# A change to a kernel

A Trainium2 kernel in raw Bass. Each change is traced through the code before it is run; then its result is given, and at the end why.

## The inputs

From the reference program:

~~~python
D_MODEL = 1024
BATCH = 1
SEQ = 256
DEPTH = 2
DEC_BATCH = 8
DEC_SEQ = 4
PAST_LEN = 256
PAGE_SIZE = 128
HEAD_DIM = 64
H_A = 8
H_B = 8
KV_B = 2
G_B = H_B // KV_B
H_IDX = 8
D_IDX = 64
MOBA_BLOCK = 256
MOBA_TOPK = 3
DSA_TOPK = 256
NUM_BUCKETS = 32
MAX_DISTANCE = 128
D_CONV = D_MODEL
CONV_W = 3
N_GROUPS = 4
EXPERTS_PER_GROUP = 8
N_EXPERTS = N_GROUPS * EXPERTS_PER_GROUP
EXPERT_TOPK = 2
D_EXPERT = D_MODEL // 2
EXPERT_ROWS = 128
MOBA_Q_CHUNK = 32
DSA_Q_CHUNK = 128
LN_EPS = 1e-5
N_ATTN_LAYERS = (DEPTH + 1) // 2
N_CONV_LAYERS = DEPTH // 2
ATTN_COLS = (H_A * HEAD_DIM, H_A * HEAD_DIM, H_A * HEAD_DIM,
             H_B * HEAD_DIM, KV_B * HEAD_DIM, KV_B * HEAD_DIM,
             H_IDX * D_IDX, D_IDX, H_IDX)
ATTN_SPLITS = tuple(int(s) for s in np.cumsum(ATTN_COLS)[:-1])
ATTN_IN = sum(ATTN_COLS)
ATTN_OUT = (H_A + H_B) * HEAD_DIM
kernel_name = 'hybrid_moba_dsa_shortconv_hmoe_step'
F32 = jnp.float32
~~~

The reference program's inputs, by name, type and shape:

~~~text
x_prompt: float32 [1, 256, 1024]
x_sample: float32 [8, 4, 1024]
cache_k_a: float32 [1, 20, 128, 8, 64]
cache_v_a: float32 [1, 20, 128, 8, 64]
cache_k_b: float32 [1, 20, 128, 2, 64]
cache_v_b: float32 [1, 20, 128, 2, 64]
cache_k_idx: float32 [1, 20, 128, 64]
state_conv: float32 [1, 8, 2, 1024]
page_table: int32 [8, 2]
rel_bias: float32 [32, 16]
w_attn_in: float32 [1, 1024, 2888]
w_attn_out: float32 [1, 1024, 1024]
w_conv_in: float32 [1, 1024, 3072]
conv_w: float32 [1, 3, 1024]
w_conv_out: float32 [1, 1024, 1024]
w_router_group: float32 [2, 1024, 4]
b_router_group: float32 [2, 4]
w_router_expert: float32 [2, 1024, 32]
b_router_expert: float32 [2, 32]
w_exp_gate: float32 [2, 32, 1024, 512]
w_exp_up: float32 [2, 32, 1024, 512]
w_exp_down: float32 [2, 32, 512, 1024]
ln_g: float32 [2, 2, 1024]
ln_b: float32 [2, 2, 1024]
~~~

## The kernel

This version passes the check below. Parts that the changes do not touch are left out, as marked.

~~~python
import math
from contextlib import ExitStack
import numpy as np
import concourse.bass as bass
from concourse import mybir
F32 = mybir.dt.float32
I32 = mybir.dt.int32
U32 = mybir.dt.uint32
ALU = mybir.AluOpType
ACT = mybir.ActivationFunctionType
AX = mybir.AxisListType
D = 1024
DC = D // 128
SEQ = 256
DEC_B, DEC_T = 8, 4
NS = DEC_B * DEC_T
NTOK = SEQ + NS
TILES = [(0, 128), (128, 128), (256, NS)]
STEPS = (0, 2, 1)
DEPTH = 2
ALPHA = (2 * DEPTH) ** 0.25
# ... lines 22 to 35 left out
NE, NG, EPG, FE = 32, 4, 8, 512
FC = FE // 128
CAP = 64
# ... lines 39 to 41 left out
TABLE_W = 388
# ... lines 43 to 54 left out
C_END = C_OH + TABLE_W
def constants():
# ... lines 57 to 70 left out
    dist = DIST0 - np.arange(TABLE_W)
# ... lines 72 to 75 left out
    for k in range(TABLE_W):
# ... lines 77 to 84 left out
def build_in(nc, t, ctx):
    def sem(name):
        return ctx.enter_context(nc.semaphore(name))
    TOTAL = 53200
    mem = ctx.enter_context(nc.sbuf_tensor("mem", [128, TOTAL], F32))
    def region(lo, hi):
        at = [lo]
        def take(*dims):
# ... lines 93 to 95 left out
            assert at[0] <= hi, (lo, hi, at[0])
# ... lines 97 to 102 left out
    SLOT = 3 * DC * FE
# ... lines 104 to 107 left out
    X = common(3, D)
    XT = common(DC, NTOK)
    LNP = common(2, D)
    WR = common(DEPTH, DC, NG + NE)
    RBI = common(DEPTH, NG + NE)
    SLOTI, SLOTM, SLOTQ, TOKI, IDXC, FLAG = common(6), common(6), common(6), common(3), common(1), common(2)
    TOKF, IDXG = common(3), common(2)
# ... lines 115 to 117 left out
    HOT, HOTK, LG, PEN, RANKT = common(3, NE), common(6, NE), common(NG + NE), common(NG), common(2, NE)
# ... lines 119 to 125 left out
    WD = [s[:, 8192:12288].rearrange("p (c n) -> p c n", c=FC) for s in slots]
    slot0 = region(S0, S0 + SLOT)
    WOUT, V, KTOK = slot0(DC, D), slot0(3, 648), slot0(3, 704)
# ... lines 129 to 135 left out
    KRAW = [sample(N_PAGES, 704) for _ in range(2)]
    KTB = [sample(6, NK_S) for _ in range(2)]
    over_bm = region(S0 + 2 * SLOT + 19 * NTOK, TOTAL)
    VRAW = [sample(N_PAGES, 640) for _ in range(2)] + [over_bm(N_PAGES, 640) for _ in range(4)] + [a[:, :, 0:640] for a in KRAW]
    KRAW.append(over_bm(N_PAGES, 704))
    OM = region(S0 + SLOT + 2 * N_PAGES * 704, S0 + 2 * SLOT)(2, 2, 512)
    QAS, QBS, QIS, PT = sample(4, DEC_B, 32), sample(DEC_B, 32), sample(DEC_B, 32), sample(4, 3, 128)
    RIS = [sample(NK_S) for _ in range(2)]
    work = region(WORK, S0)
    PTB, SELM, ACC, RELU = work(2, 2, 128), work(2, 256), work(2, 256), work(4, 256)
    SBIAS, SMASK, PS4, SCS = work(2, NK_S), work(NK_S), work(4, NK_S), work(NK_S + PADS_S)
    AC = work(C_END - C_STAY)
    TAB, RB = work(TABLE_W), work(17)
    MX, SUM, RIN = work(32), work(32), work(32)
# ... lines 150 to 161 stand in the diff
    ULT = region(S0 + SLOT + 8192, TOTAL)(D)
    cv = region(WORK, S0)
    ZT, UB, HSB, CB = cv(DC, NTOK), cv(2, SEQ + 2 + DEC_B * 6), cv(2, NTOK), cv(2, NTOK)
    behind_yg = region(WORK + 4 * D, S0)
    SCW, SCT, UL = behind_yg(D), behind_yg(DC, 19), behind_yg(DC, 18)
    bank = [ctx.enter_context(nc.psum_tensor(f"bank{i}", [128, 512], F32)) for i in range(8)]
    table_d = nc.dram_tensor("bias_table", [128, 17, TABLE_W], F32).ap()
    xrows_d = [nc.dram_tensor(f"x_rows{i}", [NTOK, D], F32).ap() for i in range(DEPTH)]
    slot_tok_d = [nc.dram_tensor(f"slot_token{i}", [SLOTS, 1], I32).ap() for i in range(DEPTH)]
    yslot_d = [nc.dram_tensor(f"slot_out{i}", [NE * CAP, D], F32).ap() for i in range(DEPTH)]
    ymore_d = [nc.dram_tensor(f"slot_more{i}", [SLOTS - NE * CAP, D], F32).ap() for i in range(DEPTH)]
# ... lines 173 to 179 stand in the diff
    idx_psum, idx_relu, idx_acc, sel_ready, comb_ready = (sem(n) for n in ("idx_psum", "idx_relu", "idx_acc", "sel_ready", "comb_ready"))
    att_S, att_scored, att_exp, att_p, att_T, att_Tevac, att_O, att_Oevac = (
        sem("att_" + n) for n in ("S", "scored", "exp", "p", "T", "Tevac", "O", "Oevac"))
    ld_k = [sem(f"ld_k{k}") for k in range(3)]
    ld_v, ld_v_pool = sem("ld_v"), sem("ld_v_pool")
    kt_psum, kt_evac, k_new, q_zero, q_cut, smp_S, smp_Sevac, smp_relu = (
        sem(n) for n in ("kt_psum", "kt_evac", "k_new", "q_zero", "q_cut", "smp_S", "smp_Sevac", "smp_relu"))
    w_psum, w_mat, sc_psum, sc_mask, rep_psum = (sem(n) for n in ("w_psum", "w_mat", "sc_psum", "sc_mask", "rep_psum"))
    smp_scored, smp_exp, smp_p, smp_T, smp_Tevac, smp_O, smp_cut, smp_yT, smp_y = (
        sem("smp_" + n) for n in ("scored", "exp", "p", "T", "Tevac", "O", "cut", "yT", "y"))
    op_psum, ln_stat, ln_rstd, ln_done = (sem(n) for n in ("op_psum", "ln_stat", "ln_rstd", "ln_done"))
    ro_psum, ro_top, ro_exp, ro_hot, ro_rank, ro_slot = (sem("ro_" + n) for n in ("psum", "top", "exp", "hot", "rank", "slot"))
    st_x, zero_set, st_zero = (sem(n) for n in ("st_x", "zero_set", "st_zero"))
    ld_wg = [sem(f"ld_wg{k}") for k in range(3)]
    ld_wu = [sem(f"ld_wu{k}") for k in range(3)]
    ld_wd = [sem(f"ld_wd{k}") for k in range(3)]
# ... lines 196 to 202 stand in the diff
    cv_in_T, cv_in, cv_psum, cv_h, cv_u, cv_z, cv_lT, cv_lsb = (
        sem("cv_" + n) for n in ("in_T", "in", "psum", "h", "u", "z", "lT", "lsb"))
    more = [{n: sem(f"more{i}_{n}") for n in ("scat", "w", "tok", "gath", "T", "Tevac", "gu", "silu", "h", "hT", "hTe", "dn", "y", "st", "more")} for i in range(DEPTH)]
    def linker(eng, own):
        n = [0]
        def link(ins):
            n[0] += 1
            ins.then_inc(own, 1)
            eng.wait_ge(own, n[0])
        return link
    def wait(eng, s, value):
        if isinstance(value, int) and value <= 0:
            return
        eng.wait_ge(s, value)
    def number(i, u):
        return 6 * i + u
    ORDER = [(2, 1, 0), (0, 2, 1)]
    def slot_of(layer, u):
        return ORDER[layer][u % 3]
# ... lines 222 to 229 stand in the diff
        return 16 * (layer * (NPAIR // 2) + q // 2 + 1)
    def ygath_count(layer, j):
        return 16 * (layer * (2 if j % 4 < 2 else 1) + j // 4 + 1)
    AHEAD, NP, NSB, SELECT = 2, 5, 4, 2
    S_BANKS = (0, 1, 6, 7)
    pages = "l p t h d -> (l p) t (h d)"
    k_caches = [(t["cache_k_a"].rearrange(pages), 0, 512), (t["cache_k_b"].rearrange(pages), 512, 128),
                (t["cache_k_idx"].rearrange("l p t d -> (l p) t d"), 640, 64)]
    v_caches = [(t["cache_v_a"].rearrange(pages), 0, 512), (t["cache_v_b"].rearrange(pages), 512, 128)]
    n_phys = k_caches[0][0].shape[0]
    def load_batch(eng, b, caches, buf, done):
        for pg in range(N_PAGES):
            page = eng.value_load(PGT[0:1, b * N_PAGES + pg:b * N_PAGES + pg + 1].bitcast(I32), min_val=0, max_val=n_phys - 1)
            for cache, lo, n in caches:
                eng.dma_start(buf[:, pg, lo:lo + n], cache[page]).then_inc(done, 16)
# ... lines 245 to 249 left out
    def _(sp):
# ... lines 251 to 255 left out
        for k, (lo, n) in enumerate(W_BLOCKS):
            if k >= 3:
                sp.wait_ge(proj_psum, PROJ_END[k - 3])
            sp.dma_start(WIN[k % 3][:, :, 0:n], w_in[:, :, lo:lo + n]).then_inc(ld_win[k % 3], 16)
        sp.dma_start(WOUT, t["w_attn_out"][0].rearrange("(c p) n -> p c n", p=128)).then_inc(ld_wout, 16)
        def load_ln(k):
            sp.dma_start(LNP[:, 0, :], t["ln_g"][k // 2, k % 2].partition_broadcast(128)).then_inc(ld_ln, 16)
            sp.dma_start(LNP[:, 1, :], t["ln_b"][k // 2, k % 2].partition_broadcast(128)).then_inc(ld_ln, 16)
# ... lines 264 to 277 left out
        for b in range(DEC_B):
            wait(sp, kt_psum, 3 * (b - 2))
# ... lines 280 to 288 left out
        def load_expert(layer, i, u, free=None):
            e, k = number(i, u), slot_of(layer, u)
            if free is not None:
                wait(sp, gu_psum, free)
            sp.dma_start(WG[k], t["w_exp_gate"][layer, e].rearrange("(p c) f -> p c f", c=DC)).then_inc(ld_wg[k], 16)
            sp.dma_start(WU[k], t["w_exp_up"][layer, e].rearrange("(p c) f -> p c f", c=DC)).then_inc(ld_wu[k], 16)
            if free is not None:
                wait(sp, dn_psum, free)
            sp.dma_start(WD[k], t["w_exp_down"][layer, e].rearrange("(c p) n -> p c n", p=128)).then_inc(ld_wd[k], 16)
        def experts(layer):
            base = NE * layer
# ... lines 300 to 302 left out
            for e in range(3, NE):
                load_expert(layer, e // 6, e % 6, base + e - 2)
            s = more[layer]
            full = sp.value_load(FLAG[0:1, layer:layer + 1].bitcast(I32), min_val=0, max_val=1)
            with sp.If(full > 0):
                sp.wait_ge(dn_psum, base + NE)
# ... lines 309 to 325 left out
        def load_conv(half, parts=range(3)):
            for part in parts:
                lo = part * D + half * 512
                sp.dma_start(WC[3 * half + part], w_cv[:, :, lo:lo + 512]).then_inc(ld_wc[half], 16)
        sp.wait_ge(gu_psum, NE - 2)
# ... lines 331 to 340 left out
        load_expert(1, 0, 0)
        sp.wait_ge(cv_psum, 24)
        load_expert(1, 0, 1)
        sp.wait_ge(cv_lsb, 1)
        sp.dma_start(t["new_conv_prompt"].rearrange("l b t d -> (l b t) d"), ULT[0:2, :]).then_inc(st_out, 16)
        sp.dma_start(t["new_conv_sample"].rearrange("l b t d -> (l b t) d"), ULT[2:18, :]).then_inc(st_out, 16)
        sp.wait_ge(st_out, 32)
        sp.wait_ge(op_psum, 6)
        experts(1)
        for j, i in enumerate(STEPS):
            lo, n = TILES[i]
            sp.wait_ge(ln_done, 9 + j + 1)
            out = t["y_prompt"][0, lo:lo + n] if n == 128 else t["y_sample"].rearrange("b t d -> (b t) d")
            sp.dma_start(out, X[0:n, i, :]).then_inc(st_out, 16)
# ... lines 355 to 361 stand in the diff
        nc.gpsimd.iota(TOKI.bitcast(I32), pattern=[[128, 3]], base=0, channel_multiplier=1).then_inc(zero_set, 1)
        pool.wait_ge(zero_set, 3)
# ... lines 364 to 369 stand in the diff
            n = 128 * (qt + 1)
            if u == 0:
                pool.wait_ge(ld_bias, 16 * 10)
            pool.wait_ge(sel_ready, qt + 1)
            wait(pool, att_scored, 2 * HA + u - 3)
            nc.gpsimd.tensor_tensor(COMB[:, u % 4, 0:n], BM[:, h, 256 - n:256] if qt == 0 else BM[:, h, 0:n],
                                    SELM[:, qt, 0:n], ALU.add).then_inc(comb_ready, 1)
        for b in range(DEC_B):
            lo = SEQ + DEC_T * b
            wait(pool, smp_S, b - 1)
            nc.gpsimd.tensor_copy(KTB[b % 2][:, 0:4, PAST:NK_S], QKVT[:, KA:KA + 4, lo:lo + DEC_T])
            nc.gpsimd.tensor_copy(KTB[b % 2][:, 4, PAST:NK_S], QKVT[:, KB, lo:lo + DEC_T])
            nc.gpsimd.tensor_copy(KTB[b % 2][0:64, 5, PAST:NK_S], QKVT[0:64, KI, lo:lo + DEC_T]).then_inc(k_new, 1)
            if b == 1:
# ... lines 384 to 392 left out
        def experts(layer):
            base = NE * layer
# ... lines 395 to 399 left out
            for q in range(NPAIR):
                Q = NPAIR * layer + q
                pool.wait_ge(ix_ready, Q + 1)
                wait(pool, xg_T, Q - 1)
# ... lines 404 to 410 left out
            pool.wait_ge(st_zero, 16 * DEPTH)
            with pool.If(full > 0):
# ... lines 413 to 416 left out
                            in_=TOKI[0:n, i:i + 1].bitcast(I32), in_offset=None).then_inc(s["scat"], 16)
                pool.wait_ge(s["scat"], 96)
                with pool.Fori(1, PASSES) as r:
                    with pool.Fori(0, NE) as e:
                        n = (r - 1) * NE + e
                        pool.wait_ge(s["T"], n)
                        pool.dma_start(IDXC[0:CAP, 0:1].bitcast(I32), slot_tok_d[layer][bass.ds((r * NE + e) * CAP, CAP)]).then_inc(s["tok"], 16)
                        pool.wait_ge(s["tok"], 16 * (n + 1))
                        pool.sem_inc(pool_passed, 1)
                        pool.indirect_dma_start(
                            out=XG[0:CAP, :], out_offset=None, in_=xrows_d[layer],
                            in_offset=bass.IndirectOffsetOnAxis(ap=IDXC[0:CAP, 0:1].bitcast(I32), axis=0),
                            bounds_check=NTOK - 1, oob_is_err=False).then_inc(s["gath"], 16)
# ... lines 430 to 437 stand in the diff
                if j >= 4:
                    pool.wait_ge(y_used, 6 * layer + j - 3)
                with pool.If(full > 0):
                    pool.indirect_dma_start(
                        out=YG[0:n, j % 4, :], out_offset=None, in_=ymore_d[layer],
                        in_offset=bass.IndirectOffsetOnAxis(ap=SLOTM[0:n, col:col + 1].bitcast(I32), axis=0),
                        bounds_check=SLOTS - NE * CAP - 1, oob_is_err=False).then_inc(s["more"], 16)
                    pool.wait_ge(s["more"], 16 * (j + 1))
                with pool.Else():
                    pool.nop()
                pool.indirect_dma_start(
                    out=YG[0:n, j % 4, :], out_offset=None, in_=yslot_d[layer],
                    in_offset=bass.IndirectOffsetOnAxis(ap=SLOTI[0:n, col:col + 1].bitcast(I32), axis=0),
                    bounds_check=NE * CAP - 1, oob_is_err=False).then_inc(ygath[j % 4], 16)
            rstd(2 * layer + 1)
        rstd(0)
        experts(0)
        rstd(2)
# ... lines 456 to 462 stand in the diff
            return nc.scalar.activation(out, in_, ACT.Silu)
# ... lines 464 to 476 stand in the diff
            act.dma_start(BM, skew(DIST0 - 128, [[pitch - 1, 128], [TABLE_W, 17], [1, 256]])).then_inc(ld_bias, 16)
            for q in range(4):
                for g in range(2):
                    act.dma_start(SBIAS[32 * q:32 * q + 32, g, :],
                                  skew(DIST0 - PAST + 8 * g * TABLE_W, [[TABLE_W, 8], [pitch - 1, 4], [1, NK_S]])).then_inc(ld_bias, 16)
            act.dma_start(SMASK[0:NS, :], skew(DIST0 - PAST + 16 * TABLE_W, [[4 * pitch, 8], [pitch - 1, 4], [1, NK_S]])).then_inc(ld_bias, 16)
        def evac_xT(k, steps=range(3)):
            for j in steps:
                lo, n = TILES[STEPS[j]]
                for half in range(2):
                    act.wait_ge(xT_psum, 6 * k + 2 * j + half + 1)
                    copy(XT[:, 4 * half:4 * half + 4, lo:lo + n],
                         bank[XT_BANKS[half]][:, :].rearrange("p (c n) -> p c n", c=4)[:, :, 0:n]).then_inc(xT_evac, 1)
        def route(layer):
            for j, i in enumerate(STEPS):
                lo, rows = TILES[i]
                act.wait_ge(ln_done, 6 * layer + j + 1)
                act.dma_start(xrows_d[layer][lo:lo + rows], X[0:rows, i, :]).then_inc(st_x, 16)
                evac_xT(2 * layer + 1, [j])
                m, n = 3 * layer + j, TILES[i][1]
                act.wait_ge(ro_top, 2 * m + 1)
                nc.scalar.activation(L8[0:n, 0:NG], L8[0:n, 0:NG], ACT.Exp, bias=GT[0:n, 0:1],
                                     accum_out=GSUM[0:n, i:i + 1]).then_inc(ro_exp, 1)
                act.wait_ge(ro_top, 2 * m + 2)
                nc.scalar.activation(RR[0:n, i:i + 1], TOP8[0:n, 1:2], ACT.Exp, bias=GT[0:n, 1:2]).then_inc(ro_exp, 1)
# ... lines 502 to 508 stand in the diff
                load_biases()
            act.wait_ge(proj_psum, g + 1)
            src = bank[4 + g % 4]
            if (tile, n) == (2, 512):
                for r in range(4):
                    last = copy(V[0:NS, 2, n // 4 * r:n // 4 * (r + 1)], src[NS * r:NS * r + NS, 0:n // 4])
                last.then_inc(proj_evac, 1)
            elif chunk is None:
                rows = TILES[tile][1]
                copy(V[0:rows, tile, col:col + n], src[0:rows, 0:n]).then_inc(proj_evac, 1)
            elif chunk == KB:
                copy(QKVT[:, KB, :], src[:, 0:NTOK])
                copy(QKVT[0:64, KBS, :], src[64:128, 0:NTOK])
                copy(QKVT[64:128, KBS, :], src[0:64, 0:NTOK]).then_inc(proj_evac, 1)
            elif chunk == KI:
                copy(QKVT[0:64, KI, :], src[0:64, 0:NTOK])
                copy(QKVT[64:128, KI, :], src[0:64, 0:NTOK]).then_inc(proj_evac, 1)
            else:
                copy(QKVT[:, chunk, :], src[:, 0:NTOK]).then_inc(proj_evac, 1)
        for i in range(2 * HI):
            n = 128 * (i // HI + 1)
            act.wait_ge(idx_psum, i + 1)
            wait(act, idx_acc, i - 3)
# ... lines 532 to 537 left out
        def evac_T(u):
            act.wait_ge(att_T, u + 1)
            wait(act, att_O, u - 1)
            copy(PTB[:, u % 2, 0:u % 2 + 1, :], bank[2 + u % 2][:, 0:128 * (u % 2 + 1)].rearrange("p (a b) -> p a b", b=128)).then_inc(att_Tevac, 1)
        for u in range(AHEAD):
            exps(u)
        for u in range(2 * HEADS):
# ... lines 545 to 547 left out
            if u % 4 == 3:
                act.wait_ge(att_O, u + 1)
                copy(YT[:, u // 4, 0:SEQ], bank[4 + (u // 4) % 2][:, 0:SEQ]).then_inc(att_Oevac, 1)
        for b in range(DEC_B):
            wait(act, smp_S, b - 1)
            for j in range(3):
# ... lines 554 to 556 left out
                if j < 2:
                    copy(KTB[b % 2][:, 0:4, 128 * j:128 * j + 128], src).then_inc(kt_evac, 1)
                else:
                    copy(KTB[b % 2][:, 4, 0:PAST], src[:, 0:2, :])
                    copy(KTB[b % 2][0:64, 5, 0:PAST], src[0:64, 2:4, :]).then_inc(kt_evac, 1)
# ... lines 562 to 564 left out
        for js in ((0, 1), (2, 3)):
            for j in js:
                act.wait_ge(smp_scored, j + 1)
                nc.scalar.activation(PS4[:, j, :], PS4[:, j, :], ACT.Exp, bias=SMX[:, j:j + 1],
                                     accum_out=SSUM[:, j:j + 1]).then_inc(smp_exp, 1)
            for j in js:
                act.wait_ge(smp_T, j + 1)
                copy(PT[:, j, :, :], bank[2 + j % 2][:, 0:384].rearrange("p (a b) -> p a b", b=128)).then_inc(smp_Tevac, 1)
        for mixer in range(2):
            act.wait_ge(smp_yT, mixer + 1)
            copy(YT[:, 4 * mixer:4 * mixer + 4, SEQ:NTOK],
                 bank[4 + mixer][:, 0:4 * NS].rearrange("p (c n) -> p c n", c=4)).then_inc(smp_y, 1)
        def experts(layer):
            base = NE * layer
            def store(row0, table, y, done):
                return act.dma_start(table[bass.ds(row0, CAP)].rearrange("j (h n) -> h j n", h=2),
# ... lines 581 to 599 stand in the diff
                wait(act, ht_T, E - 1)
                silu(HID[CAP:2 * CAP, k, :], bank[2 + k][0:CAP, :]).then_inc(silu_done, 1)
                if nxt is not None:
                    gathered(*nxt)
                if before is not None:
                    output(*before)
            gathered(0, 0)
            for e in range(NE):
                q = e // 2 + 1
                step(e // 6, e % 6, ((e - 1) // 6, (e - 1) % 6) if e else None, (q // 3, q % 3) if e % 2 and q < NPAIR else None)
# ... lines 610 to 617 stand in the diff
                        n = (r - 1) * NE + e
                        act.wait_ge(s["T"], n + 1)
                        copy(XGT[0][:, :, 0:CAP], bank[0][:, 0:DC * CAP].rearrange("p (c n) -> p c n", c=DC)).then_inc(s["Tevac"], 1)
                        act.wait_ge(s["gu"], n + 1)
                        silu(HID[CAP:2 * CAP, 0, :], bank[2][0:CAP, :]).then_inc(s["silu"], 1)
                        act.wait_ge(s["dn"], n + 1)
                        act.wait_ge(s["st"], 16 * n)
                        copy(YO[0:2 * CAP, 0, :], bank[6][0:2 * CAP, :]).then_inc(s["y"], 1)
                        act.wait_ge(s["y"], n + 1)
                        store(n * CAP, ymore_d[layer], YO[0:2 * CAP, 0, :], s["st"])
                act.wait_ge(s["st"], 16 * n_more)
            with act.Else():
                act.nop()
            for j, i in enumerate(STEPS):
# ... lines 632 to 640 left out
        copy(SCT, bank[7][:, 0:DC * 19].rearrange("p (c n) -> p c n", c=DC)).then_inc(cv_in, 1)
        evac_xT(2)
        for j in range(DC):
            k = j % 2
            act.wait_ge(cv_psum, 3 * j + 1)
            wait(act, cv_u, j - 1)
            copy(HSB[:, k, :], bank[3 * k][:, 0:NTOK]).then_inc(cv_h, 1)
        act.wait_ge(cv_lT, 1)
        copy(ULT[0:18, 0:512], bank[6][0:18, :])
        copy(ULT[0:18, 512:D], bank[7][0:18, :]).then_inc(cv_lsb, 1)
# ... lines 651 to 653 left out
    def _(dve):
        link = linker(dve, dve_own)
# ... lines 656 to 659 left out
        for g in range(6):
# ... lines 661 to 663 left out
            lo, cols = (0, 512) if part == 0 else (512, 192)
            V_.tensor_copy(KTOK[0:n, i, lo:lo + cols], bank[g % 4][0:n, 0:cols]).then_inc(ktok_evac, 1)
# ... lines 666 to 689 left out
        def score(u):
# ... lines 691 to 693 left out
            wait(dve, att_T, u - NP + 1)
# ... lines 695 to 717 left out
        for h in range(HA):
            p, c = 64 * (h % 2), h // 2
            kv = 64 * (h // (HB // KVB))
            def cut(lo, chunk):
                return QKVT[lo:lo + 64, chunk, SEQ:NTOK].rearrange("p (b q) -> p b q", b=DEC_B)
# ... lines 723 to 737 left out
        def norm_sample(j):
# ... lines 739 to 742 left out
            V_.tensor_tensor(PN[:, j, :].rearrange("p (b q) -> p b q", b=DEC_B),
                             PS4[:, j, PAST:NK_S].unsqueeze(1).to_broadcast([128, DEC_B, DEC_T]),
# ... lines 745 to 752 left out
        mask = HM.unsqueeze(2).to_broadcast([128, 8, HD])
# ... lines 754 to 765 left out
        for g in range(2):
            dve.wait_ge(smp_O, 2 + g + 1)
            for kv in range(KVB):
                heads = slice(HB // KVB * kv, HB // KVB * (kv + 1))
                last = V_.tensor_tensor(OM[:, 1, g, :].rearrange("p (h d) -> p h d", h=HB)[:, heads, :],
                                        bank[6 + g][:, HD * kv:HD * kv + HD].unsqueeze(1).to_broadcast([128, HB // KVB, HD]),
                                        mask[:, heads, :], ALU.mult)
            last.then_inc(smp_cut, 1)
        def norm_rows(k, j):
# ... lines 775 to 778 left out
            link(V_.bn_stats(STATS[0:n, 6:12], X[0:n, i, 512:D]))
# ... lines 780 to 785 left out
        def mixed(layer, j):
# ... lines 787 to 789 left out
            parts = ([bank[2 * i + half][:, :] for half in range(2)] if n == 128
                     else [bank[4][NS * r:NS * r + NS, 0:D // 4] for r in range(4)])
            for r, y in enumerate(parts):
                w = D // len(parts)
# ... lines 794 to 797 left out
        def choose(layer, j):
# ... lines 799 to 803 left out
            link(V_.tensor_tensor(LG[0:n, :], bank[LG_BANKS[j]][0:n, 0:NG + NE], RBI[0:n, layer, :], ALU.add))
            link(V_.tensor_copy(L8[0:n, 0:NG], LG[0:n, 0:NG]))
# ... lines 806 to 809 left out
            link(V_.tensor_scalar(PEN[0:n, :], IOTA[0:n, 0:NG], GT[0:n, 2:3], None, ALU.is_equal))
            link(V_.tensor_scalar(PEN[0:n, :], PEN[0:n, :], -1.0, -NEG, ALU.add, ALU.mult))
            le = LG[0:n, NG:NG + NE]
            link(V_.tensor_tensor(le.rearrange("p (g e) -> p g e", g=NG), le.rearrange("p (g e) -> p g e", g=NG),
                                  PEN[0:n, :].unsqueeze(2).to_broadcast([n, NG, EPG]), ALU.add))
# ... lines 815 to 818 left out
            for k in range(2):
                link(V_.tensor_scalar(HOTK[0:n, 2 * i + k, :], IOTA[0:n, :], EF[0:n, 2 * i + k:2 * i + k + 1], None, ALU.is_equal))
            V_.tensor_tensor(HOT[0:n, i, :], HOTK[0:n, 2 * i, :], HOTK[0:n, 2 * i + 1, :], ALU.add).then_inc(ro_hot, 1)
        def rank(layer, j):
            i = STEPS[j]
            n = TILES[i][1]
            dve.wait_ge(ro_rank, 3 * layer + j + 1)
            link(V_.tensor_tensor(RANKT[0:n], bank[RK_BANKS[j]][0:n, 0:NE].unsqueeze(1).to_broadcast([n, 2, NE]),
                                  HOTK[0:n, 2 * i:2 * i + 2, :], ALU.mult))
            link(V_.tensor_reduce(RK[0:n, 2 * i:2 * i + 2], RANKT[0:n], AX.X, ALU.add))
        def choose_rows(layer, i, v):
            q = 3 * i + v
            Q = NE // 2 * layer + q
            if not (isinstance(q, int) and q == 0):
# ... lines 833 to 839 stand in the diff
            dve.wait_ge(oh_half, Q + 1)
            for j, (_, n) in enumerate(TILES):
                last = V_.scalar_tensor_tensor(OHP[0:n, v, j, :], IOTA_PAIR[0:n], SLOTQ[0:n, 2 * j + 1:2 * j + 2], OHP[0:n, v, j, :],
                                               ALU.is_equal, ALU.add)
            last.then_inc(oh_ready, 1)
        def find_rows(layer, q):
            Q = NPAIR * layer + q
            dve.wait_ge(ix_psum, Q + 1)
            wait(dve, xr_ld[q % 2], row_loads(layer, q) - 16)
            V_.tensor_scalar(IDXG[:, q % 2:q % 2 + 1].bitcast(I32), bank[q % 2][:, 0:1], float(NOWHERE), None,
                             ALU.add).then_inc(ix_ready, 1)
        def route(layer):
            for buf, value in ((L8, NEG), (RK, 0.0), (EF, 0.0)):
                last = V_.memset(buf, value)
            link(last)
            dve.wait_ge(ld_small, 8 * 16)
# ... lines 856 to 888 left out
        def experts(layer):
            base = NE * layer
            def hidden(i, u, q):
                E, k = base + number(i, u), u % 2
                dve.wait_ge(silu_done, E + 1)
                h = HID[CAP:2 * CAP, k, :]
# ... lines 895 to 897 left out
                dve.wait_ge(ht_T, E + 1)
                wait(dve, dn_psum, E - 1)
                V_.tensor_copy(HT[:, k, :, :], bank[4 + k][:, 0:FC * CAP].rearrange("p (f n) -> p f n", f=FC)).then_inc(ht_evac, 1)
# ... lines 901 to 907 left out
            with dve.If(full > 0):
                with dve.Fori(1, PASSES) as r:
                    with dve.Fori(0, NE) as e:
                        n = (r - 1) * NE + e
                        dve.wait_ge(s["silu"], n + 1)
                        V_.tensor_tensor(HID[CAP:2 * CAP, 0, :], HID[CAP:2 * CAP, 0, :], bank[2][CAP:2 * CAP, :], ALU.mult).then_inc(s["h"], 1)
                        dve.wait_ge(s["hT"], n + 1)
                        V_.tensor_copy(HT[:, 0, :, :], bank[4][:, 0:FC * CAP].rearrange("p (f n) -> p f n", f=FC)).then_inc(s["hTe"], 1)
# ... lines 916 to 958 left out
    def _(pe):
        mm = nc.tensor.matmul
# ... lines 961 to 964 left out
        mm(bank[7][0:17, 0:TABLE_W], RB[0:33, :], OH[0:33, :], start=True, stop=True).then_inc(tab_psum, 1)
        def transpose_x(k, steps=range(3)):
            for j in steps:
                i = STEPS[j]
                n = TILES[i][1]
                for half in range(2):
                    m = 6 * k + 2 * j + half
                    wait(pe, xT_evac, m - 1)
# ... lines 973 to 979 left out
        for g, (load, lo, n, chunk, tile, _) in enumerate(PROJ):
            if g == 0 or PROJ[g - 1][0] != load:
                pe.wait_ge(ld_win[load % 3], 16 * (load // 3 + 1))
            wait(pe, proj_evac, g - 3)
            w = WIN[load % 3][:, :, lo:lo + n]
            out = bank[4 + g % 4]
            for c in range(DC):
                if (tile, n) == (2, 512):
                    for r in range(4):
                        last = mm(out[NS * r:NS * r + NS, 0:n // 4], XT[:, c, SEQ:NTOK], w[:, c, n // 4 * r:n // 4 * (r + 1)],
                                  start=c == 0, stop=c == DC - 1)
                elif chunk is None:
                    tok, rows = TILES[tile]
                    last = mm(out[0:rows, 0:n], XT[:, c, tok:tok + rows], w[:, c, :], start=c == 0, stop=c == DC - 1)
                else:
                    last = mm(out[0:n, 0:NTOK], w[:, c, :], XT[:, c, :], start=c == 0, stop=c == DC - 1)
            last.then_inc(proj_psum, 1)
        pe.wait_ge(proj_evac, len(PROJ))
        for g in range(6):
            (lo, n), part = TILES[g // 2], g % 2
            wait(pe, ktok_evac, g - 3)
            out = bank[g % 4]
            if part == 0:
                for c in range(4):
                    last = tr(out[0:n, 128 * c:128 * c + 128], QKVT[:, KA + c, lo:lo + n], 128)
            else:
                tr(out[0:n, 0:128], QKVT[:, KB, lo:lo + n], 128)
                last = tr(out[0:n, 128:192], QKVT[0:64, KI, lo:lo + n], 64)
            last.then_inc(ktok_psum, 1)
        pe.wait_ge(ktok_evac, 6)
        for i in range(2 * HI):
            qt, h = i // HI, i % HI
            p, n = 64 * (h % 2), 128 * (qt + 1)
            wait(pe, idx_relu, i - 3)
            mm(bank[i % 4][:, 0:n], QKVT[p:p + 64, QI + h // 2, 128 * qt:128 * qt + 128], QKVT[p:p + 64, KI, 0:n],
               start=True, stop=True).then_inc(idx_psum, 1)
        pe.wait_ge(idx_relu, 2 * HI)
        def scores(u):
# ... lines 1018 to 1024 left out
            wait(pe, att_scored, u - NSB + 1)
            mm(bank[S_BANKS[u % NSB]][:, 0:n], QKVT[p:p + 64, q, 128 * qt:128 * qt + 128], QKVT[p:p + 64, k, 0:n],
               start=True, stop=True).then_inc(att_S, 1)
        def transpose_p(u):
            pe.wait_ge(att_p, u + 1)
            wait(pe, att_Tevac, u - 1)
# ... lines 1031 to 1033 left out
        def values(u):
            h, qt = u // 2, u % 2
            pe.wait_ge(att_Tevac, u + 1)
            if u % 4 == 0:
                wait(pe, att_Oevac, u // 4 - 1)
            col = 64 * h if h < HA else 512 + 64 * ((h - HA) // (HB // KVB))
            out = bank[4 + (h // 2) % 2][64 * (h % 2):64 * (h % 2) + 64, 128 * qt:128 * qt + 128]
            for kt in range(qt + 1):
                last = mm(out, V[:, kt, col:col + 64], PTB[:, u % 2, kt, :], start=kt == 0, stop=kt == qt)
# ... lines 1043 to 1052 left out
        def project_small(feat, w):
            lo = TILES[2][0]
            for c in range(DC):
                for r in range(4):
                    last = mm(bank[4][NS * r:NS * r + NS, 0:D // 4], feat[:, c, lo:lo + NS],
                              w[:, c, D // 4 * r:D // 4 * (r + 1)], start=c == 0, stop=c == DC - 1)
            last.then_inc(op_psum, 1)
        def project(i, half, feat, w, chunks=range(DC)):
            lo, n = TILES[i]
            for c in chunks:
                last = mm(bank[2 * i + half][0:n, :], feat[:, c, lo:lo + n], w[:, c, 512 * half:512 * half + 512],
# ... lines 1064 to 1067 left out
        for g in range(2):
            last = mm(bank[7][:, 8 * g:8 * g + 8], REP[0:NS, 128 * g:128 * g + 128], V[0:NS, 2, 640:648], start=True, stop=True)
        last.then_inc(w_psum, 1)
        pe.wait_ge(q_cut, 1)
        def transpose_keys(b):
            pe.wait_ge(ld_k[b % 3], 16 * 3 * N_PAGES * (b // 3 + 1))
            for j in range(3):
                g = 3 * b + j
                wait(pe, kt_evac, g - 3)
# ... lines 1077 to 1085 left out
        for b in range(DEC_B):
# ... lines 1087 to 1094 left out
            for c in range(4):
                mm(bank[4][rows, 0:NK_S], QAS[:, c, b, :], KTB[b % 2][:, c, :], start=c == 0, stop=c == 3)
            mm(bank[5][rows, 0:NK_S], QBS[:, b, :], KTB[b % 2][:, 4, :], start=True, stop=True)
            mm(bank[6][rows, 0:NK_S], QIS[0:64, b, :], KTB[b % 2][0:64, 5, :], start=True, stop=True).then_inc(smp_S, 1)
        pe.wait_ge(smp_relu, 2)
        pe.wait_ge(w_mat, 2)
        for g in range(2):
            last = mm(bank[7][0:NS, 0:NK_S], WM[:, g, :], RIS[g], start=g == 0, stop=g == 1)
# ... lines 1103 to 1108 left out
        def values_sample(mixer, g, lo, n):
            for kt in range(3):
                for r in range(4):
                    rows = slice(32 * r, 32 * r + 32)
                    v = VRAW[4 * g + r][:, kt, lo:lo + n] if kt < 2 else V[0:NS, 2, lo:lo + n]
                    p = PT[:, 2 * mixer + g, kt, rows] if kt < 2 else PT[0:NS, 2 * mixer + g, 2, rows]
                    last = mm(bank[4 + 2 * mixer + g][rows, 0:n], p, v, start=kt == 0, stop=kt == 2)
            last.then_inc(smp_O, 1)
        def to_tokens(mixer):
            pe.wait_ge(smp_cut, 2 * mixer + 2)
            for c in range(4):
                for g in range(2):
                    last = mm(bank[4 + mixer][:, NS * c:NS * c + NS], OM[:, mixer, g, 128 * c:128 * c + 128],
# ... lines 1122 to 1134 left out
        for g in range(2):
            mm(bank[6 + g][:, 0:NK_S], REP[0:NS, 128 * g:128 * g + 128], SMASK[0:NS, :], start=True, stop=True).then_inc(rep_psum, 1)
# ... lines 1137 to 1145 left out
        def logits(layer, j):
            k, (lo, n) = 2 * layer + 1, TILES[STEPS[j]]
# ... lines 1148 to 1150 left out
            for c in range(DC):
                last = mm(bank[LG_BANKS[j]][0:n, 0:NG + NE], XT[:, c, lo:lo + n], WR[:, layer, c, :], start=c == 0, stop=c == DC - 1)
            last.then_inc(ro_psum, 1)
        def ranks(layer, j):
            pe.wait_ge(ro_hot, 3 * layer + j + 1)
            out, (_, n) = bank[RK_BANKS[j]], TILES[STEPS[j]]
            for q in range(j):
                rows = TILES[STEPS[q]][1]
                mm(out[0:n, 0:NE], ONE[0:rows, 0:n], HOT[0:rows, STEPS[q], :], start=q == 0, stop=False)
            last = mm(out[0:n, 0:NE], TRI[0:n, 0:n], HOT[0:n, STEPS[j], :], start=j == 0, stop=True)
            if j == 2:
                for q in range(3):
                    rows = TILES[STEPS[q]][1]
                    last = mm(out[0:1, NE:2 * NE], ONE[0:rows, 0:1], HOT[0:rows, STEPS[q], :], start=q == 0, stop=q == 2)
            last.then_inc(ro_rank, 1)
        def mix_and_route(layer, feat, w):
# ... lines 1167 to 1170 left out
            pe.wait_ge(ld_small, 8 * 16)
# ... lines 1172 to 1181 left out
        def experts(layer):
            base = NE * layer
            def chunk(x, c):
                return x.rearrange("n (p c) -> n p c", c=DC)[:, :, c]
            def gate_up(x, wg, wu, out, up_ready=None):
                for c in range(DC):
                    mm(out[0:CAP, :], x[:, c, :], wg[:, c, :], start=c == 0, stop=c == DC - 1)
                    if c == 0 and up_ready is not None:
                        pe.wait_ge(*up_ready)
                    last = mm(out[CAP:2 * CAP, :], x[:, c, :], wu[:, c, :], start=c == 0, stop=c == DC - 1)
                return last
            def transpose_h(h, out):
                for f in range(FC):
                    last = tr(out[:, CAP * f:CAP * f + CAP], h[:, 128 * f:128 * f + 128], None)
                return last
            def down(h, wd, out):
                for f in range(FC):
                    for half in range(2):
                        last = mm(out[CAP * half:CAP * half + CAP, :], h[:, f, :], wd[:, f, 512 * half:512 * half + 512],
                                  start=f == 0, stop=f == FC - 1)
                return last
            def find_rows(q):
# ... lines 1204 to 1210 stand in the diff
                pe.wait_ge(xr_ld[q % 2], row_loads(layer, q))
                wait(pe, xg_evac, Q)
                pe.wait_ge(ix_ready, min(Q + 2, NPAIR * (layer + 1)))
                for c in range(DC):
                    last = tr(bank[c // 4][:, 2 * CAP * (c % 4):2 * CAP * (c % 4 + 1)], chunk(XROW[:, q % 2, :], c), 2 * CAP)
                last.then_inc(xg_T, 1)
            def output(i, u):
                E, k, s = base + number(i, u), u % 2, slot_of(layer, u)
                pe.wait_ge(ht_evac, E + 1)
                wait(pe, y_evac, E - 1)
                pe.wait_ge(ld_wd[s], slot_loads(layer, i, u))
# ... lines 1222 to 1229 stand in the diff
                        (ld_wu[s], slot_loads(layer, i, u))).then_inc(gu_psum, 1)
                if e % 2 == 0 and e // 2 + 2 < NPAIR:
                    find_rows(e // 2 + 2)
                if e % 2 == 1 and e // 2 + 1 < NPAIR:
                    gathered(e // 2 + 1)
                if before is not None:
                    output(*before)
                pe.wait_ge(h_done, E + 1)
                wait(pe, ht_evac, E - 1)
                pe.sem_inc(pe_passed, 1)
                transpose_h(HID[CAP:2 * CAP, k, :], bank[4 + k]).then_inc(ht_T, 1)
            pe.wait_ge(zero_set, 4)
            for q in range(2):
                find_rows(q)
# ... lines 1244 to 1251 left out
            pe.wait_ge(y_evac, base + NE)
            with pe.If(full > 0):
                with pe.Fori(1, PASSES) as r:
                    with pe.Fori(0, NE) as e:
# ... lines 1256 to 1263 left out
                        gate_up(XGT[0][:, :, 0:CAP], WG[0], WU[0], bank[2]).then_inc(s["gu"], 1)
                        pe.wait_ge(s["h"], n + 1)
                        pe.sem_inc(pe_passed, 1)
                        transpose_h(HID[CAP:2 * CAP, 0, :], bank[4]).then_inc(s["hT"], 1)
                        pe.wait_ge(s["hTe"], n + 1)
                        pe.wait_ge(s["y"], n)
                        down(HT[:, 0, :, :], WD[0], bank[6]).then_inc(s["dn"], 1)
# ... lines 1271 to 1285 left out
        for j in range(DC):
# ... lines 1287 to 1289 left out
            wait(pe, cv_z, j - 1)
            for part in range(3):
                w = WC[3 * half + part]
                for c in range(DC):
                    last = mm(bank[3 * (j % 2) + part][:, 0:NTOK], w[:, c, 128 * (j % 4):128 * (j % 4) + 128], XT[:, c, :],
# ... lines 1295 to 1304 left out
_INS = ["x_prompt", "x_sample", "cache_k_a", "cache_v_a", "cache_k_b", "cache_v_b", "cache_k_idx", "state_conv", "page_table",
        "rel_bias", "w_attn_in", "w_attn_out", "w_conv_in", "conv_w", "w_conv_out", "w_router_group", "b_router_group",
        "w_router_expert", "b_router_expert", "w_exp_gate", "w_exp_up", "w_exp_down", "ln_g", "ln_b"]
_OUTS = [("y_prompt", (1, SEQ, D)), ("y_sample", (DEC_B, DEC_T, D)),
         ("new_k_a_prompt", (1, 1, SEQ, HA, HD)), ("new_v_a_prompt", (1, 1, SEQ, HA, HD)),
         ("new_k_b_prompt", (1, 1, SEQ, KVB, HD)), ("new_v_b_prompt", (1, 1, SEQ, KVB, HD)),
         ("new_k_idx_prompt", (1, 1, SEQ, HD)), ("new_conv_prompt", (1, 1, 2, D)),
         ("new_k_a_sample", (1, DEC_B, DEC_T, HA, HD)), ("new_v_a_sample", (1, DEC_B, DEC_T, HA, HD)),
         ("new_k_b_sample", (1, DEC_B, DEC_T, KVB, HD)), ("new_v_b_sample", (1, DEC_B, DEC_T, KVB, HD)),
         ("new_k_idx_sample", (1, DEC_B, DEC_T, HD)), ("new_conv_sample", (1, DEC_B, 2, D))]
# ... lines 1315 to 1329 left out
~~~

## The check

Each version is built for the chip and then run in the instruction-level simulator with its race detector on. The run must end, and the outputs must be finite and agree with the reference within bounds. A version can fail by a data race, a semaphore race, a deadlock, NaN or inf, wrong values, a read of memory that it has not written, or a refusal by the build. The simulator fills memory that was never written with NaN and refuses most reads of bytes that still belong to an earlier tile.

## Change 1, to the kernel above

~~~diff
--- before.py
+++ after.py
@@ -150,12 +150,13 @@
     SMX, SSUM, SRIN, MX8, WVT, WV, WM, PGT, PN = work(4), work(4), work(4), work(8), work(8), work(2), work(2, 32), work(16), work(4, 32)
     REP, PAT, HM, NEW, OH = (AC[:, a - C_STAY:b - C_STAY] for a, b in (
         (C_REP, C_PAT), (C_PAT, C_HM), (C_HM, C_NEW), (C_NEW, C_OH), (C_OH, C_END)))
+    NYO = 4
     moe = region(WORK, S0)
-    HID, HT, YO, OHP = moe(2, FE), moe(2, FC, CAP), moe(2, D // 2), moe(3, 3, 2 * CAP)
+    HID, HT, YO, OHP = moe(2, FE), moe(2, FC, CAP), moe(NYO, D // 2), moe(2, 3, 2 * CAP)
     XROW = moe(2, D)
     XG = XROW[:, 0, :]
     XT2 = XT.rearrange("p c n -> p (c n)")
-    XGT = [a.rearrange("p (c n) -> p c n", c=DC) for a in (XT2[:, 0:DC * 2 * CAP], XT2[:, DC * 2 * CAP:2 * DC * 2 * CAP], moe(DC * 2 * CAP))]
+    XGT = [a.rearrange("p (c n) -> p c n", c=DC) for a in (XT2[:, 0:DC * 2 * CAP], XT2[:, DC * 2 * CAP:2 * DC * 2 * CAP])]
     YG = region(WORK, S0)(4, D)
     WC = [slots[2 * (k // 3)][:, 4096 * (k % 3):4096 * (k % 3 + 1)].rearrange("p (c n) -> p c n", c=DC) for k in range(6)]
     WCO = region(S0 + SLOT, TOTAL)(DC, D)
@@ -173,7 +174,7 @@
     ld_const, ld_x, ld_small, ld_rb, ld_ln, ld_pt, ld_wout = (sem("ld_" + n) for n in ("const", "x", "small", "rb", "ln", "pt", "wout"))
     ld_win = [sem(f"ld_win{k}") for k in range(3)]
     st_rows, st_out, st_tab, ld_bias, ld_state = (sem(n) for n in ("st_rows", "st_out", "st_tab", "ld_bias", "ld_state"))
-    act_own, dve_own, pool_own = sem("act_own"), sem("dve_own"), sem("pool_own")
+    dve_own = sem("dve_own")
     rb_zero, rb_set, tab_psum, tab_sb = (sem(n) for n in ("rb_zero", "rb_set", "tab_psum", "tab_sb"))
     xT_psum, xT_evac, proj_psum, proj_evac = (sem(n) for n in ("xT_psum", "xT_evac", "proj_psum", "proj_evac"))
     ktok_psum, ktok_evac = sem("ktok_psum"), sem("ktok_evac")
@@ -196,7 +197,7 @@
     oh_slot, oh_half, oh_ready, ix_psum, ix_ready, xg_T, xg_evac, gu_psum, silu_done, h_done, ht_T, ht_evac, dn_psum, y_evac = (
         sem(n) for n in ("oh_slot", "oh_half", "oh_ready", "ix_psum", "ix_ready", "xg_T", "xg_evac", "gu_psum", "silu_done", "h_done", "ht_T", "ht_evac", "dn_psum", "y_evac"))
     xr_ld = [sem(f"xr_ld{k}") for k in range(2)]
-    st_y = [sem(f"st_y{k}") for k in range(2)]
+    st_y = [sem(f"st_y{k}") for k in range(NYO)]
     ygath = [sem(f"ygath{k}") for k in range(4)]
     y_gated, y_used, pe_passed, pool_passed = sem("y_gated"), sem("y_used"), sem("pe_passed"), sem("pool_passed")
     ld_wc = [sem(f"ld_wc{k}") for k in range(2)]
@@ -222,8 +223,8 @@
     def slot_loads(layer, i, u):
         before = sum(1 for e in range(layer * NE) if slot_of(0, e) == slot_of(layer, u))
         return 16 * (before + 2 * i + u // 3 + 1)
-    def store_count(layer, i, u):
-        return 16 * (layer * (NE // 2) + 3 * i + u // 2 + 1)
+    def store_count(layer, e):
+        return 16 * (layer * (NE // NYO) + e // NYO + 1)
     NOWHERE = 4096
     NPAIR = NE // 2
     def row_loads(layer, q):
@@ -355,7 +356,6 @@
         sp.wait_ge(st_out, 80)
     @block.gpsimd
     def _(pool):
-        link = linker(pool, pool_own)
         nc.gpsimd.memset(ZERO.bitcast(I32), NTOK).then_inc(zero_set, 1)
         nc.gpsimd.memset(NEGH, -0.5).then_inc(zero_set, 1)
         pool.wait_ge(zero_set, 2)
@@ -364,6 +364,11 @@
         nc.gpsimd.tensor_scalar(TOKF, TOKI.bitcast(I32), float(-NOWHERE), None, ALU.add).then_inc(zero_set, 1)
         for layer in range(DEPTH):
             pool.dma_start(slot_tok_d[layer].rearrange("(p n) o -> p (n o)", p=128), ZERO.bitcast(I32)).then_inc(st_zero, 16)
+        for i in range(DEPTH):
+            pool.dma_start(WR[:, i, :, 0:NG], t["w_router_group"][i].rearrange("(c p) n -> p c n", p=128)).then_inc(ld_small, 16)
+            pool.dma_start(WR[:, i, :, NG:NG + NE], t["w_router_expert"][i].rearrange("(c p) n -> p c n", p=128)).then_inc(ld_small, 16)
+            pool.dma_start(RBI[:, i, 0:NG], t["b_router_group"][i].partition_broadcast(128)).then_inc(ld_small, 16)
+            pool.dma_start(RBI[:, i, NG:NG + NE], t["b_router_expert"][i].partition_broadcast(128)).then_inc(ld_small, 16)
         pool.wait_ge(proj_evac, len(PROJ))
         for u in range(2 * HB):
             h, qt = HA + u // 2, u % 2
@@ -430,8 +435,8 @@
                 pool.wait_ge(s["st"], 16 * n_more)
             with pool.Else():
                 pool.nop()
-            for k in range(2):
-                pool.wait_ge(st_y[k], 16 * (NE // 2) * (layer + 1))
+            for k in range(NYO):
+                pool.wait_ge(st_y[k], 16 * (NE // NYO) * (layer + 1))
             for j in range(6):
                 i = STEPS[j // 2]
                 n, col = TILES[i][1], 2 * i + j % 2
@@ -456,7 +461,6 @@
         experts(1)
     @block.scalar
     def _(act):
-        link = linker(act, act_own)
         def copy(out, in_):
             return nc.scalar.copy(out, in_)
         def silu(out, in_):
@@ -464,13 +468,8 @@
         act.wait_ge(rb_zero, 1)
         act.dma_start(RB[0:32, 0:16], t["rel_bias"]).then_inc(ld_rb, 16)
         act.dma_start(PGT[0:1, :].bitcast(I32), t["page_table"].rearrange("(o b) n -> o (b n)", o=1)).then_inc(ld_pt, 16)
-        for i in range(DEPTH):
-            act.dma_start(WR[:, i, :, 0:NG], t["w_router_group"][i].rearrange("(c p) n -> p c n", p=128)).then_inc(ld_small, 16)
-            act.dma_start(WR[:, i, :, NG:NG + NE], t["w_router_expert"][i].rearrange("(c p) n -> p c n", p=128)).then_inc(ld_small, 16)
-            act.dma_start(RBI[:, i, 0:NG], t["b_router_group"][i].partition_broadcast(128)).then_inc(ld_small, 16)
-            act.dma_start(RBI[:, i, NG:NG + NE], t["b_router_expert"][i].partition_broadcast(128)).then_inc(ld_small, 16)
         def load_biases():
-            act.wait_ge(st_tab, 16)
+            act.wait_ge(st_tab, 32)
             def skew(offset, dims):
                 return bass.AP(tensor=table_d.tensor, offset=offset, ap=dims)
             pitch = 17 * TABLE_W
@@ -502,7 +501,9 @@
         act.wait_ge(tab_psum, 1)
         copy(TAB[0:17, :], bank[7][0:17, 0:TABLE_W]).then_inc(tab_sb, 1)
         act.wait_ge(tab_sb, 1)
-        act.dma_start(table_d.rearrange("p h n -> h p n"), TAB[0:17, :].unsqueeze(1).to_broadcast([17, 128, TABLE_W])).then_inc(st_tab, 16)
+        for lo, n in ((0, 16), (16, 1)):
+            act.dma_start(table_d[:, lo:lo + n, :].rearrange("p h n -> h p n"),
+                          TAB[lo:lo + n, :].unsqueeze(1).to_broadcast([n, 128, TABLE_W])).then_inc(st_tab, 16)
         evac_xT(0)
         for g, (_, _, n, chunk, tile, col) in enumerate(PROJ):
             if g == 12:
@@ -581,19 +582,21 @@
                                      y).then_inc(done, 16)
             def gathered(i, v):
                 Q = base // 2 + 3 * i + v
+                v = (3 * i + v) % 2
                 act.wait_ge(xg_T, Q + 1)
-                wait(act, gu_psum, 2 * Q - 4)
+                wait(act, gu_psum, 2 * Q - 2)
                 for half in range(2):
                     last = copy(XGT[v][:, 4 * half:4 * half + 4, :],
                                 bank[half][:, 0:8 * CAP].rearrange("p (c n) -> p c n", c=4))
                 last.then_inc(xg_evac, 1)
             def output(i, u):
-                E, k = base + number(i, u), u % 2
+                e = number(i, u)
+                E, k, b = base + e, u % 2, e % NYO
                 act.wait_ge(dn_psum, E + 1)
-                wait(act, st_y[k], store_count(layer, i, u) - 16)
-                copy(YO[0:2 * CAP, k, :], bank[6 + k][0:2 * CAP, :]).then_inc(y_evac, 1)
+                wait(act, st_y[b], store_count(layer, e) - 16)
+                copy(YO[0:2 * CAP, b, :], bank[6 + k][0:2 * CAP, :]).then_inc(y_evac, 1)
                 act.wait_ge(y_evac, E + 1)
-                store(number(i, u) * CAP, yslot_d[layer], YO[0:2 * CAP, k, :], st_y[k])
+                store(e * CAP, yslot_d[layer], YO[0:2 * CAP, b, :], st_y[b])
             def step(i, u, before, nxt):
                 E, k = base + number(i, u), u % 2
                 act.wait_ge(gu_psum, E + 1)
@@ -610,8 +613,8 @@
             output(NE // 6, NE % 6 - 1)
             s = more[layer]
             full = act.value_load(FLAG[0:1, layer:layer + 1].bitcast(I32), min_val=0, max_val=1)
-            for k in range(2):
-                act.wait_ge(st_y[k], 16 * (NE // 2) * (layer + 1))
+            for k in range(NYO):
+                act.wait_ge(st_y[k], 16 * (NE // NYO) * (layer + 1))
             with act.If(full > 0):
                 with act.Fori(1, PASSES) as r:
                     with act.Fori(0, NE) as e:
@@ -833,7 +836,8 @@
                 dve.wait_ge(oh_ready, Q)
                 V_.tensor_scalar(SLOTQ, SLOTQ, float(-2 * CAP), None, ALU.add).then_inc(oh_slot, 1)
             dve.wait_ge(oh_slot, Q + 1)
-            wait(dve, ix_psum, Q - 2)
+            v = q % 2
+            wait(dve, ix_psum, Q - 1)
             for j, (_, n) in enumerate(TILES):
                 last = V_.tensor_scalar(OHP[0:n, v, j, :], IOTA_PAIR[0:n], SLOTQ[0:n, 2 * j:2 * j + 1], None, ALU.is_equal)
             last.then_inc(oh_half, 1)
@@ -1204,7 +1208,7 @@
                 Q = NPAIR * layer + q
                 pe.wait_ge(oh_ready, Q + 1)
                 for j, (_, n) in enumerate(TILES):
-                    last = mm(bank[q % 2][:, 0:1], OHP[0:n, q % 3, j, :], TOKF[0:n, j:j + 1], start=j == 0, stop=j == 2)
+                    last = mm(bank[q % 2][:, 0:1], OHP[0:n, q % 2, j, :], TOKF[0:n, j:j + 1], start=j == 0, stop=j == 2)
                 last.then_inc(ix_psum, 1)
             def gathered(q):
                 Q = NPAIR * layer + q
@@ -1222,8 +1226,8 @@
                 down(HT[:, k, :, :], WD[s], bank[6 + k]).then_inc(dn_psum, 1)
             def step(i, u, before):
                 e = number(i, u)
-                E, k, s, v = base + number(i, u), u % 2, slot_of(layer, u), u // 2
-                pe.wait_ge(xg_evac, base // 2 + 3 * i + v + 1)
+                E, k, s, v = base + number(i, u), u % 2, slot_of(layer, u), e // 2 % 2
+                pe.wait_ge(xg_evac, base // 2 + e // 2 + 1)
                 wait(pe, h_done, E - 1)
                 pe.wait_ge(ld_wg[s], slot_loads(layer, i, u))
                 gate_up(XGT[v][:, :, CAP * k:CAP * k + CAP], WG[s], WU[s], bank[2 + k],
~~~

### Trace

1. Inventory, in diff order.
 - a: NYO=4. YO grows from 2 to 4 buffers, OHP shrinks from 3 to 2, and the third XGT buffer goes.
 - b: `act_own` and `pool_own` are dropped.
 - c: `st_y` has NYO semaphores.
 - d: `store_count(layer, e)` counts by NYO.
 - e: Pool loses `link` and gains eight loads of WR/RBI on `ld_small`.
 - f: Pool waits on the four `st_y`.
 - g: Act loses `link` and those eight loads; `st_tab` is waited to 32.
 - h: the table store is split in heads 0..15 and 16.
 - i: Act `gathered` uses XGT[q % 2] and `gu_psum` 2Q-2; `output` uses YO[e % 4].
 - j: Act waits on the four `st_y` before the overflow branch.
 - k: DVE `choose_rows` uses OHP[q % 2] and waits `ix_psum` Q-1.
 - l: PE `find_rows` reads OHP[q % 2]; `step` reads XGT[e // 2 % 2].

2. Space, in words per partition from WORK. Before: HID 1024, HT 512, YO 1024, OHP 1152, XROW 2048, XGT[2] 1024, total 6784. After: 1024, 512, 2048, 768, 2048, total 6400. It is smaller, so the assertion that held still holds. New places: YO 1536..3584, OHP 3584..4352, XROW 4352..6400.

3. Do the moved buffers hit live attention data? PTB to RELU end at 2560, and SBIAS, SMASK, PS4, SCS, the AC constants, TAB and RB follow. The OHP writes need the slots of all tokens, hence the `ro_rank` of all three tiles. Those come after PE's `logits`, which come after every attention matmul. PS4, REP and TAB have had their last readers by then. XROW gathers come later still, after `ix_ready`. For the OHP writes and the XROW gathers the dependence on routing closes this.

4. YG is 0..4096 and is written by Pool after the experts. It covers all four YO buffers and part of OHP. Pool's loop `for k in range(NYO)` waits for every `st_y` store that reads YO, and `pool.wait_ge(s["st"], 16 * n_more)` for the overflow stores. OHP's last reader is PE's `find_rows(15)`, before `gathered(15)`, whose XGT copy feeds experts 30 and 31 and so the stores that Pool waits for. XROW no longer lies under YG.

5. Conv buffers: ZT 2304, UB 612, HSB 576, CB 576 give 4068; SCW is 4096..5120, SCT to 5272, UL to 5416. In the passing version 4096..5416 lay wholly in XROW; now 4096..4352 is OHP's tail. Can the SCW load meet an OHP read? The wait in front of that load is left out. It had to protect XROW there, and pair 15's row transpose stands behind all `find_rows` matmuls on PE, which complete in order; any wait that covers the last XROW read covers OHP. In layer 1, OHP is written only after routing, which follows conv's projection.

6. YO counts. Each buffer gets 32/4 = 8 stores a layer. `wait(act, st_y[b], store_count(layer, e) - 16)`: layer 0, e=0..3 gives 0, skipped. e=4, b=0: 16·(0+1+1)-16 = 16, the store of e=0. e=31, b=3: 16·8-16 = 112, seven stores. Layer 1, e=0: 16·9-16 = 128, all eight. With one store in flight per semaphore at each wait, another store's partial increments cannot fill the count. Final waits 16·8·(layer+1) are 128 and 256. Bank: k = u % 2, and 6i is even, so it equals e % 2 and agrees with PE's `bank[6 + k]`. The store row `e * CAP` is as before.

7. Overflow path: it writes YO[0], XGT[0] and XROW[0]. Act has waited all `st_y` at 128 or 256 first, and gu_psum 32 in its last `step`. Nothing new is exposed there.

8. XGT with two buffers. Q=0, 1: the wait is -2, 0, skipped. Q=2 writes XGT[0], last read by experts 0 and 1, so `gu_psum` 2 is needed; 2·2-2 = 2. Q=9: 16, experts 14 and 15 are pair 7, same parity. Q=15: 28, pair 13. Layer 1, Q=16: 30; NPAIR is 16, so parity holds across layers. Deadlock? Act calls `gathered(q)` at e=2q-1 after waiting `gu_psum` E+1 = 2Q, so 2Q-2 is already met. The closure-local `v` is reassigned after Q is computed, so Q is unaffected.

9. PE side: e=0, 1: v=0, `xg_evac` 1; e=2, 3: v=1, 2; e=30, 31: v=15 % 2 = 1, count 16. Old `3 * i + v` with u // 2 equals e // 2. Act's buffer for pair 15 is also 1. XGT[0] and XGT[1] take 2048 of XT's 2304 words. Logits' reads of XT precede `xg_T` on PE, whose matmuls complete in program order.

10. OHP with two buffers. `choose_rows` q=2 overwrites the buffer of q=0, needing `ix_psum` 1; Q-1 = 1. q=15 needs 14. Layer 1 q=0: 15, pair 14 of layer 0 used buffer 0. q=1: 16. The new `v = q % 2` stands before both OHP writes and the `scalar_tensor_tensor`. PE reads `q % 2`.

11. Can the tighter wait stall DVE in a cycle? PE does `find_rows(0)` and `find_rows(1)` at entry, needing from DVE only `oh_ready` 1 and 2 in layer 0, then q = e // 2 + 2 at even e. If q=2 is built ahead, it needs `find_rows(0)`, which needs nothing later from DVE. q=3 needs `find_rows(1)`, also at entry; q=4 needs `find_rows(2)`, at e=0 before PE waits `h_done` 1. DVE's exact call places are left out. PE needs q at e=2q-4, while `find_rows(q-2)` is at e=2q-8, four experts earlier. A cycle would need DVE to build q before finishing expert 2q-9; nothing printed shows such a lead.

12. Semaphores: two dropped, two added, so the total is unchanged. No printed Act or Pool line calls `link`; `linker` is still used by DVE.

13. Moved router loads: they write WR and RBI in `common`, from Pool's queue. Eight increments of 16 still sum to 128, and PE and DVE wait `8 * 16`. No cast, contiguous last dims, and they stand before `pool.wait_ge(proj_evac, ...)`, so nothing delays them in a cycle.

14. Table store. Heads 0..15: source [16,128,388] and destination the same; head 16: [1,128,388], start partition 16. Together they cover all 17 rows. Both stores are issued before Act's `load_biases()` at g=12, and `act.wait_ge(st_tab, 32)` is the sum of both, so both have landed before the skewed reads.

15. Weighing: no fault is found. The riskiest new access is the reuse of XGT[q % 2], closed by `wait(act, gu_psum, 2 * Q - 2)`; next is OHP[q % 2], closed by `wait(dve, ix_psum, Q - 1)`. What remains open is DVE's unseen call order. The forecast is a pass.

Verdict before the run: it passes the check (chance of passing: 90 in 100).

### Result

The version passed the check. It also gave the right result on a Trainium2 chip.

## Why change 1 passed

A near version failed with a data race:

~~~text
RaceCondition: Single-core race (core 0)
READ(mem) without proper synchronization with prior op WRITE(mem) which is Activation instruction #214, but this READ is only synchronized with Activation instructions through #213.
Prior Instruction I-2270 : ACT TensorCopy wait:S[gu_psum]>=2 out=[dt.float32@mem_set+3584:[[53200, 128], [1, 512]]] in=[dt.float32@bank0_set:[[512, 128], [1, 512]]] 
Current Instruction I-6338 :  PE Matmult wait:S[ld_wg1]>=32 out=[dt.float32@bank2_set:[[512, 64], [1, 512]]] in=[dt.float32@mem_set+28624:[[53200, 128], [1, 512]], dt.float32@mem_set+3584:[[53200, 128], [1, 64]]] start_tensor_calc=True stop_tensor_calc=False tile_size=(128, 64) tile_position=(0, 0) 
~~~

From that version to this one:

~~~diff
--- before.py
+++ after.py
@@ -1228,5 +1228,5 @@
                 e = number(i, u)
                 E, k, s, v = base + number(i, u), u % 2, slot_of(layer, u), e // 2 % 2
-                pe.wait_ge(xg_evac, base // 2 + 3 * i + v + 1)
+                pe.wait_ge(xg_evac, base // 2 + e // 2 + 1)
                 wait(pe, h_done, E - 1)
                 pe.wait_ge(ld_wg[s], slot_loads(layer, i, u))
~~~

The easiest break is PE's read of the two-buffer XGT. Once `v` in `step` became the buffer index `e // 2 % 2`, it could no longer serve as the pair's place in the count. `pe.wait_ge(xg_evac, base // 2 + e // 2 + 1)` keeps the two apart: expert 4 waits for 3, the copy of pair 2.

The near version kept `3 * i + v` with the new `v`. For expert 4 (i=0, v=0) it waits for 1. The message fits. `ld_wg1` at 32 is expert 4's gate weight (slot 1, second load). The Activation copy I-2270 waits `gu_psum` 2 = 2·2-2, so it is pair 2 written to XGT[0]. PE Matmult I-6338 reads the same address, ordered only through Activation #213, while the write is #214. Expert 6 would have waited for 5 where 4 is due, and the fifth copy needs expert 7: likely a hang, not run.

The rule comes from the code and the message: a reader must wait for the cumulative count of its own pair. The opposite order, overwrite after read, is held by `wait(act, gu_psum, 2 * Q - 2)`.

The trace in hindsight. The forecast was right. Step 9 decided it: pair index e // 2 gives counts 1, 2 and finally 16, and it notes that the old `3 * i + v` equalled e // 2. It skips expert 4, where the near version broke; the printed line gives 3 there. Step 8 closes the reverse hazard, with 2, 16, 28 and 30 recounted correctly. Step 7's "gu_psum 32 in its last `step`" holds for layer 0 only; in layer 1 the value is 64, and the conclusion stands. Steps 5, 11 and 12 rested in part on left-out lines: the wait before the SCW load, DVE's call order, and unseen uses of `link`. The pass settles these doubts for the simulator, and the chip run gave the right result.

To carry over. When the number of buffers in a rotation changes, check that the buffer index (modulo) and the cumulative semaphore count are computed separately. Evaluate the wait at the first trip that reuses a buffer, here expert 4.
